# A change to a kernel

A Trainium2 kernel in Tile. Each change is traced through the code before it is run; then its result is given, and at the end why.

## The inputs

From the reference program:

~~~python
D_MODEL = 1024
BATCH = 1
SEQ = 512
DEPTH = 2
CTX_LEN = 256
GRID_W = 64
A_WIDTH = 512
A_GROUPS = 4
CHUNK = 128
B_HEADS = 8
B_QK_DIM = 64
B_V_DIM = 2 * B_QK_DIM
B_WIDTH = B_HEADS * B_V_DIM
QK_COLS = 2 * B_HEADS * B_QK_DIM
Q_BLOCK = 128
ROPE_THETA = 10000.0
C_WIDTH = 512
CONV_W = 3
N_BRANCH = 3
D_FF = 2816
EPS = 1e-6
A_U = 0
A_V = A_U + A_WIDTH
B_Q = A_V + A_WIDTH
B_K = B_Q + QK_COLS
B_V = B_K + QK_COLS
C_IN = B_V + B_WIDTH
GATE = C_IN + 3 * C_WIDTH
IN_COLS = GATE + N_BRANCH * D_MODEL
kernel_name = 'hybrid_sgu_diffattn_shortconv_dit'
_drawn_inputs = setup_inputs
def setup_inputs(seed: int = 0) -> dict:
    key = jax.random.key(seed)
    ks = jax.random.split(key, 32)
    D = D_MODEL
    def nrm(k, shape, scale):
        return jax.random.normal(k, shape, jnp.float32) * scale
    return {
        'x': nrm(ks[0], (BATCH, SEQ, D), 1.0),
        'c': nrm(ks[1], (BATCH, D), 1.0),
        'ctx': nrm(ks[2], (BATCH, CTX_LEN, D), 1.0),
        'c_ctx': nrm(ks[3], (D,), 1.0),
        'ada_w': nrm(ks[4], (DEPTH, D, 6 * D), 0.5 * D ** -0.5),
        'ada_b': nrm(ks[5], (DEPTH, 6 * D), 0.02),
        'norm1_g': 1.0 + nrm(ks[6], (DEPTH, D), 0.02),
        'norm2_g': 1.0 + nrm(ks[7], (DEPTH, D), 0.02),
        'w_in': nrm(ks[8], (DEPTH, D, IN_COLS), D ** -0.5),
        'sgu_ln_g': 1.0 + nrm(ks[9], (DEPTH, A_WIDTH), 0.02),
        'sgu_w': nrm(ks[10], (DEPTH, A_GROUPS, CHUNK, CHUNK), CHUNK ** -0.5),
        'sgu_b': 1.0 + nrm(ks[11], (DEPTH, A_GROUPS, CHUNK), 0.02),
        'q_norm_g': 1.0 + nrm(ks[12], (DEPTH, B_QK_DIM), 0.02),
        'k_norm_g': 1.0 + nrm(ks[13], (DEPTH, B_QK_DIM), 0.02),
        'lam_q1': nrm(ks[14], (DEPTH, B_QK_DIM), 0.1),
        'lam_k1': nrm(ks[15], (DEPTH, B_QK_DIM), 0.1),
        'lam_q2': nrm(ks[16], (DEPTH, B_QK_DIM), 0.1),
        'lam_k2': nrm(ks[17], (DEPTH, B_QK_DIM), 0.1),
        'subln_g': 1.0 + nrm(ks[18], (DEPTH, B_V_DIM), 0.02),
        'conv_w': nrm(ks[19], (DEPTH, CONV_W, C_WIDTH), CONV_W ** -0.5),
        'w_br_a': nrm(ks[20], (DEPTH, A_WIDTH, D), A_WIDTH ** -0.5),
        'w_br_b': nrm(ks[21], (DEPTH, B_WIDTH, D), B_WIDTH ** -0.5),
        'w_br_c': nrm(ks[22], (DEPTH, C_WIDTH, D), C_WIDTH ** -0.5),
        'w_out': nrm(ks[23], (DEPTH, D, D), D ** -0.5),
        'ffn_up': nrm(ks[24], (DEPTH, D, 2 * D_FF), D ** -0.5),
        'ffn_conv_w': nrm(ks[25], (DEPTH, CONV_W, 2 * D_FF), CONV_W ** -0.5),
        'ffn_conv_b': nrm(ks[26], (DEPTH, 2 * D_FF), 0.02),
        'ffn_down': nrm(ks[27], (DEPTH, D_FF, D), D_FF ** -0.5),
    }
def setup_inputs(seed=0):
    import zlib
    import numpy as np
    out = dict(_drawn_inputs(seed))
    spreads = {}
    factors = {'norm1_g': 4.613,
     'norm2_g': 17.838,
     'sgu_ln_g': 50.845,
     'sgu_b': 50.054,
     'q_norm_g': 32.15,
     'k_norm_g': 27.687,
     'lam_q1': 3.558,
     'lam_k1': 11.266,
     'lam_q2': 3.613,
     'lam_k2': 4.852,
     'subln_g': 200.0,
     'ffn_conv_b': 21.031}
    for name, (base, spread) in spreads.items():
        noise = np.random.default_rng([zlib.crc32(name.encode()), seed]).standard_normal(out[name].shape)
        drawn = base * np.exp(spread * noise) if base else spread * noise
        out[name] = __import__('jax').numpy.asarray(drawn.astype(out[name].dtype))
    for name, factor in factors.items():
        out[name] = (out[name] * factor).astype(out[name].dtype)
    return out
~~~

## The kernel

This version passes the check below. Parts that the changes do not touch are left out, as marked.

~~~python
import math
from contextlib import ExitStack
from itertools import islice
import numpy as np
import concourse.bass as bass
import concourse.tile as tile
from concourse import mybir
from concourse.masks import make_identity
F32 = mybir.dt.float32
F32R = mybir.dt.float32r
I32 = mybir.dt.int32
AF = mybir.ActivationFunctionType
ALU = mybir.AluOpType
AX = mybir.AxisListType
PSUM = bass.MemoryType.PSUM
DRAM = bass.MemoryType.DRAM
NL, NC, T, D = 512, 256, 768, 1024
NH, QD, VD = 8, 64, 128
FF = 2816
NFT = FF // 128
EPS = 1e-6
GROUPS = [(0, 8), (8, 16), (16, 22)]
C_U, C_VS, C_Q, C_K, C_V, C_C, C_G = 0, 512, 1024, 2048, 3072, 4096, 5632
PC_ADAB, PC_N1, PC_N2, PC_CW, PC_FW, PC_FB, PC_SUB, PC_LNG = 0, 48, 56, 64, 76, 208, 252, 253
PC_N = 257
RW_QG, RW_KG, RW_QS, RW_KS, RW_LAM, RW_N = 0, 64, 128, 192, 256, 512
N_HALF = 2 * (NH * 3 + 12 + 4 + 4 + 24 + 8 + 8 + 8 + 44 + 24)
N_ADA = 8 * 24
N_LAST = 3
def weave(*gens):
    act = [[g, 0.0, float(tot)] for g, tot in gens]
    while act:
        act.sort(key=lambda e: e[1] / e[2])
        e = act[0]
        try:
            e[1] += next(e[0])
        except StopIteration:
            act.remove(e)
class Stream:
    def __init__(self, nc, dram, pool, rbufs, sbufs):
        self.nc, self.dram, self.pool = nc, dram, pool
        self.rbufs, self.sbufs = rbufs, sbufs
        self.lo_eng = nc.vector
        self.keys, self.loaded, self.split = [], 0, 0
        self.raw, self.hl = {}, {}
    def load_to(self, n):
        n = min(n, N_HALF)
        while self.loaded < n:
            i = self.loaded
            t = self.pool.tile([128, 1024], F32, tag="wraw", bufs=self.rbufs, name="wraw")
            self.nc.sync.dma_start(t, self.dram[i])
            self.raw[i] = t
            self.loaded += 1
    def split_to(self, n):
        n = min(n, N_HALF)
        while self.split < n:
            i = self.split
            self.load_to(i + 1)
            raw = self.raw.pop(i)
            hi = self.pool.tile([128, 1024], F32R, tag="whi", bufs=self.sbufs, name="whi")
            lo = self.pool.tile([128, 1024], F32R, tag="wlo", bufs=self.sbufs, name="wlo")
            self.nc.scalar.copy(hi, raw)
            self.lo_eng.tensor_tensor(lo, raw, hi.bitcast(F32), ALU.subtract)
            self.hl[i] = (hi, lo)
            self.split += 1
    def take(self, *key, ahead=1):
        i = len(self.keys)
        self.keys.append(key)
        self.split_to(i + 1 + ahead)
        self.load_to(i + 1 + ahead + self.rbufs)
        return self.hl.pop(i)
    def ahead(self):
        i = len(self.keys) + 2
        self.split_to(i)
        self.load_to(i + self.rbufs)
class Raw:
    def __init__(self, nc, dram, pool, bufs):
        self.nc, self.dram, self.pool, self.bufs, self.limit = nc, dram, pool, bufs, 0
        self.keys, self.loaded, self.raw = [], 0, {}
    def load_to(self, n):
        while self.loaded < min(n, self.limit):
            i = self.loaded
            t = self.pool.tile([128, 512], F32, tag="araw", bufs=self.bufs, name="araw")
            self.eng.dma_start(t, self.dram[i])
            self.raw[i] = t
            self.loaded += 1
    def start(self, pool, chunks, bufs, eng):
        self.eng = eng
        self.pool, self.bufs = pool, bufs
        self.limit = len(self.keys) + 8 * chunks
        self.load_to(len(self.keys) + min(bufs, 2))
    def take(self, *key):
        i = len(self.keys)
        self.keys.append(key)
        self.load_to(i + 1)
        return self.raw.pop(i)
class Net:
    def __init__(self, tc, d, out):
        self.tc, self.nc, self.d, self.out = tc, tc.nc, d, out
        self.later, self.pre = [], {}
        self.np = 0
    def rsqrt(self, pool, v, n, tag):
        y = pool.tile([128, n], F32, tag=tag + "y", bufs=1, name="rsy")
        t = pool.tile([128, n], F32, tag=tag + "t", bufs=1, name="rst")
        nv = pool.tile([128, n], F32, tag=tag + "n", bufs=1, name="rsn")
        self.rsqrt_in(y, v, t, nv)
        return y
    def rsqrt_in(self, y, v, t, nv):
        nc = self.nc
        nc.vector.tensor_scalar(y.bitcast(I32), v.bitcast(I32), 1, None, ALU.logical_shift_right)
        nc.vector.tensor_scalar(y.bitcast(I32), y.bitcast(I32), -1, 0x5F3759DF, ALU.mult, ALU.add)
        nc.vector.tensor_scalar(nv, v, -0.5, None, ALU.mult)
        for _ in range(3):
            nc.vector.tensor_tensor(t, y, y, ALU.mult)
            nc.vector.tensor_tensor(t, t, nv, ALU.mult)
            nc.vector.scalar_tensor_tensor(y, t, 1.5, y, ALU.add, ALU.mult)
    def split(self, hi, lo, x):
        self.nc.scalar.copy(hi, x)
        self.nc.vector.tensor_tensor(lo, x, hi.bitcast(F32), ALU.subtract)
    def gemm(self, w, ks, xs, segs, pss, c0=0, first=True, last=True):
        nc = self.nc
        hi, lo = w
        n = len(ks)
        for i, k in enumerate(ks):
            hh = hi[:, (c0 + k) * 128:(c0 + k + 1) * 128]
# ... lines 126 to 133 left out
    def fm(self, key, ks=None, xs=None, segs=None, w=None, c0=0, ahead=True):
        if key in self.pre:
            self.flush()
            return self.pre.pop(key)
        segs = segs or self.segs
        w = w or self.ws.take(*key)
        pss = [self.mm.tile([128, 512], F32, tag="mm", name="mm") for _ in segs]
        self.gemm(w, ks or list(range(8)), xs or self.h, segs, pss, c0)
        if ahead:
            self.ws.ahead()
            self.flush()
        return pss
    def flush(self):
        todo, self.later = self.later, []
        for f in todo:
            f()
    def ada_fin(self, cols, l, n):
        for s, c in enumerate(cols):
            self.nc.vector.tensor_tensor(self.mod[l][s][:, 4 * n:4 * n + 4], c,
                                         self.pc[l][:, PC_ADAB + 4 * n:PC_ADAB + 4 * n + 4], ALU.add)
    def ada_pe(self, l, n):
        nc = self.nc
        ps = self.ad.tile([128, 512], F32, tag="ad", name="ad")
        for q in range(8):
            raw = self.ast.take(l, n, q)
            nc.tensor.matmul(ps[0:2, :], lhsT=self.silu[:, q, :], rhs=raw, start=(q == 0), stop=(q == 7))
            self.ast.load_to(len(self.ast.keys) + self.ast.bufs)
            if q < 7:
                yield 1000
        rows = self.small.tile([2, 512], F32, tag="adarow", bufs=1, name="adarow")
        nc.scalar.copy(rows, ps[0:2, :])
        yield 1000
        def fin():
            pt = self.ad.tile([128, 512], F32, tag="ad", name="ad")
            for i in range(4):
                nc.tensor.transpose(pt[:, 2 * i:2 * i + 2], rows[:, i * 128:(i + 1) * 128], self.ident[0:2, 0:2])
            pv = pt[:, 0:8].rearrange("p (i s) -> p s i", s=2)
            self.ada_fin([pv[:, s, :] for s in range(2)], l, n)
        yield fin
    def ada_dve(self, l, n):
        nc = self.nc
        ns = 2 if l == 0 or n < 4 else 1
        acc = [self.ast.pool.tile([128, 512], F32, tag=f"aacc{s}", bufs=2, name="aacc") for s in range(ns)]
        for q in range(8):
            raw = self.ast.take(l, n, q)
            for s in range(ns):
                sc = self.silu[:, q, s:s + 1]
                if q == 0:
                    nc.vector.tensor_scalar(acc[s], raw, sc, None, ALU.mult)
                else:
                    nc.vector.scalar_tensor_tensor(acc[s], raw, sc, acc[s], ALU.mult, ALU.add)
            self.ast.load_to(len(self.ast.keys) + self.ast.bufs)
            yield 500 * ns
        def fin():
            pt = self.ad.tile([128, 512], F32, tag="ad", name="ad")
            for s in range(ns):
                for i in range(4):
                    nc.tensor.matmul(pt[:, 4 * s + i:4 * s + i + 1], lhsT=acc[s][:, i * 128:(i + 1) * 128],
                                     rhs=self.ones[:, 0:1], start=True, stop=True)
            self.ada_fin([pt[:, 4 * s:4 * s + 4] for s in range(ns)], l, n)
        yield fin
    def ada_chunks(self, f, lst):
        pend = None
        for l, n in lst:
            for i, r in enumerate(f(l, n)):
                if pend and i == 1:
                    pend()
                    pend = None
                if callable(r):
                    pend = r
                else:
                    yield r
        if pend:
            pend()
        yield 500
    def scales(self, l, which):
        nc = self.nc
        g = self.pc[l][:, (PC_N1, PC_N2)[which]:(PC_N1, PC_N2)[which] + 8]
        b0 = 24 * which
        res = []
        for s in range(2 if l == 0 or which == 0 else 1):
            a = self.small.tile([128, 8], F32, tag=f"A{s}", bufs=2, name="acol")
            nc.vector.scalar_tensor_tensor(a, self.mod[l][s][:, b0 + 8:b0 + 16], 1.0, g, ALU.add, ALU.mult)
            res.append((a, self.mod[l][s][:, b0:b0 + 8]))
        return res
    def sq_acc(self, pool, k, x, o, m):
        nc = self.nc
        if k == 0:
            if o == 0:
                self.acc = pool.tile([128, T], F32, tag="nacc", bufs=1, name="nacc")
            nc.scalar.activation(self.acc[:, o:o + m], x, AF.Square)
        else:
            s = pool.tile([128, T], F32, tag="nsq", bufs=2, name="nsq")
            nc.scalar.activation(s[:, o:o + m], x, AF.Square)
            nc.vector.tensor_tensor(self.acc[:, o:o + m], self.acc[:, o:o + m], s[:, o:o + m], ALU.add)
    def norm_stat(self, o, m):
        nc = self.nc
        nb = m // 128
        ps = self.ad.tile([128, 512], F32, tag="ad", name="st")
        for b in range(nb):
            nc.tensor.matmul(ps[:, b * 128:(b + 1) * 128], lhsT=self.acc[:, o + b * 128:o + (b + 1) * 128],
                             rhs=self.ones, start=True, stop=True)
        v = self.small.tile([128, nb], F32, tag=f"nv{nb}", bufs=2, name="nv")
        nc.vector.tensor_scalar(v, ps.rearrange("p (b c) -> p b c", c=128)[:, 0:nb, 0], 1.0 / D, EPS, ALU.mult, ALU.add)
        return self.rsqrt(self.small, v, nb, f"n{nb}")
    def norm_rows(self, dst, r, m):
        nc = self.nc
        ps = self.ad.tile([128, 512], F32, tag="ad", name="st")
        for b in range(m // 128):
            nc.tensor.matmul(ps[:, b * 128:(b + 1) * 128], lhsT=r[:, b:b + 1].to_broadcast([128, 128]),
                             rhs=self.ident, start=True, stop=True)
        nc.scalar.copy(dst, ps[:, :m])
    def norm_h(self):
        self.h = []
        for k in range(8):
            hh = self.slots.tile([128, T], F32R, tag=f"H{2 * k}", name="hh")
            hl = self.slots.tile([128, T], F32R, tag=f"H{2 * k + 1}", name="hl")
            self.h.append((hh, hl))
    def norm_apply(self, tmp, sc, xs, rb, seg):
        nc = self.nc
        o, m, s = seg
        a, b = sc[s]
        def scaled(k):
            t = tmp()[:, :m]
            nc.vector.scalar_tensor_tensor(t, xs[k], a[:, k:k + 1], rb, ALU.mult, ALU.mult)
            return t
# ... lines 260 to 267 left out
    def parts(self):
        return [(0, 512, 0), (512, 256, 1)] if len(self.segs) == 2 else [(0, 256, 0), (256, 256, 0)]
    def boundary(self, pool, l, which, xt, pkeys, segs, tail=None, xb=None, tmpb=None):
        parts = self.parts()
# ... lines 272 to 274 left out
        tmp = lambda: pool.tile([128, T], F32, tag="nsq", bufs=2, name="nt")
        rb = pool.tile([128, T], F32, tag="rb", bufs=1, name="rb")
# ... lines 277 to 279 left out
        if tail:
            tkeys, ks, xs, resid = tail
            lo_eng, self.ws.lo_eng = self.ws.lo_eng, self.nc.gpsimd
            ws = [self.ws.take(*key, ahead=0 if i else len(tkeys) - 1) for i, key in enumerate(tkeys)]
            m0 = 8 - len(tkeys)
            for i, w in enumerate(ws):
                ps = self.mm.tile([128, 512], F32, tag="mm", name="mm")
                self.gemm(w, ks, xs, [parts[0]], [ps])
                resid(m0 + i, parts[0], ps)
            for i, w in enumerate(ws):
                ps = self.mm.tile([128, 512], F32, tag="mm", name="mm")
# ... lines 291 to 305 left out
        for k in range(8):
            for i, key in enumerate(pkeys):
                if k == 0:
                    ws.append(self.ws.take(*key, ahead=0))
                    pss.append([self.mm.tile([128, 512], F32, tag="mm", name="mm")])
# ... lines 311 to 322 left out
        if both:
            if len(segs) == 2:
                for p in pss:
                    p.append(self.mm.tile([128, 512], F32, tag="mm", name="mm"))
# ... lines 327 to 336 left out
    def attn_load(self, l):
        nc = self.nc
        rl = self.slots.tile([128, T], F32, tag="A7", name="rl")
        nc.gpsimd.dma_start(rl[:, 0:RW_N], self.d["rows"][l:l + 1, :].to_broadcast([128, RW_N]))
        cs = self.slots.tile([128, T], F32, tag="B0", name="cs")[:, 0:512].rearrange("p (i b c) -> p i b c", i=2, b=4)
        nc.gpsimd.dma_start(cs, self.d["rope"])
        return rl, cs
    def attn_setup(self, l, pool, rl, cs):
        nc = self.nc
        row = rl[:, 0:RW_N]
        self.cosg = pool.tile([128, 2, 8, 64], F32, tag="cosg", name="cosg")
        self.sing = pool.tile([128, 2, 8, 64], F32, tag="sing", name="sing")
        self.gqk = pool.tile([128, 2, 64], F32, tag="gqk", name="gqk")
# ... lines 350 to 361 left out
        ls = pool.tile([128, 2], F32, tag="ls", name="ls")
        nc.vector.tensor_reduce(ls, lt, AX.X, ALU.add)
        nc.scalar.activation(ls, ls, AF.Exp)
        self.neglam = self.small.tile([128, 1], F32, tag="neglam", bufs=2, name="neglam")
        lam_init = 0.8 - 0.6 * math.exp(-0.3 * l)
        nc.vector.tensor_scalar(self.neglam, ls[:, 1:2], ls[:, 0:1], -lam_init, ALU.subtract, ALU.add)
    def qk_proj(self, l, h, pool, st):
# ... lines 369 to 371 left out
        zs = pool.tile([128, 2, 6, 128], F32, tag="zs", bufs=1, name="zs")
        ss = pool.tile([128, 3, 8], F32, tag="ss", bufs=1, name="ss")
        def stats(c):
            q0 = 0 if l == 0 or c < 2 else 1
            sq = pool.tile([128, 2, 256], F32, tag="rt", bufs=2, name="sq")
            nc.scalar.activation(sq[:, q0:], zs[:, q0:, 2 * c:2 * c + 2, :].rearrange("p q b c -> p q (b c)"), AF.Square)
            nc.vector.tensor_reduce(ss[:, c, 4 * q0:], sq[:, q0:].rearrange("p q (s c) -> p (q s) c", c=64), AX.X, ALU.add)
        for b in range(6 if l == 0 else 4):
            ps = self.mm.tile([128, 512], F32, tag="mm", name="mm")
# ... lines 381 to 396 left out
        if l == 1:
            ps = self.mm.tile([128, 512], F32, tag="mm", name="mm")
# ... lines 399 to 408 left out
            kc = pool.tile([128, 2, 4, 64], F32, tag="ry", bufs=2, name="kc").rearrange("p q s c -> p (q s c)")[:, :256]
            nc.scalar.copy(kc, ps[:, :256])
            yield 1300
            pt = self.mm.tile([128, 512], F32, tag="mm", name="mmT")
# ... lines 413 to 418 left out
    def qk_norm(self, l, h, pool, st):
        nc = self.nc
        ssf = st["ss"].rearrange("p c s -> p (c s)")
        if l == 1:
            nc.vector.memset(ssf[:, 16:20], 1.0)
        nc.vector.tensor_scalar(ssf, ssf, 1.0 / QD, EPS, ALU.mult, ALU.add)
        st["r"] = self.rsqrt(pool, ssf, 24, "qk")
    def qk_rope(self, l, c, pool, st):
# ... lines 427 to 432 left out
        yt = pool.tile([128, 2, 4, 64], F32, tag="ry", bufs=2, name="ry")
        y = yt[:, q0:]
        if c < 2:
            t2 = pool.tile([128, 2, 4, 64], F32, tag="rt", bufs=2, name="rt")
# ... lines 437 to 444 left out
        if q0 == 0:
            qs = pool.tile([128, 4, 192], F32R, tag="qs", bufs=2, name="qs")
# ... lines 447 to 449 left out
        ks = pool.tile([128, 4, 128], F32R, tag="ks", bufs=2, name="ks")
# ... lines 451 to 453 left out
    def qk_tr(self, l, h, pool, st):
        nc = self.nc
        qT = pool.tile([128, 2, 2, T], F32R, tag="qT", bufs=1, name="qT")
        kT = [self.slots.tile([128, T], F32R, tag=f"B{1 + a}", name="kT") for a in range(2)]
        st["rope", 1] = self.qk_rope(l, 1, pool, st)
        yield 1500
        for c in range(3):
            qs, ks = st.pop(("rope", c))
            t0 = c * 256
            for v in range(3):
                if v < 2 and c == 2 and l == 1:
                    continue
                pt = self.mm.tile([128, 512], F32R, tag="mm", name="mmT")
# ... lines 467 to 480 left out
    def v_proj(self, l, h, pool, st):
        nc = self.nc
        w = self.ws.take("v", l, h)
        zv = self.slots.tile([128, T], F32, tag="B0", name="zv")
        for o, m, _ in ((0, 512, 0), (512, 256, 1)):
            ps = self.mm.tile([128, 512], F32, tag="mm", name="mm")
# ... lines 487 to 495 left out
    def v_tr(self, l, h, pool, st):
        nc = self.nc
        zv = st["zv"]
        vh = pool.tile([128, 6, 128], F32R, tag="vh", bufs=1, name="vh")
        vl = pool.tile([128, 6, 128], F32R, tag="vl", bufs=1, name="vl")
        st["vh"], st["vl"] = vh, vl
        for b0, nb in ((0, 4), (4, 2)):
            pt = self.mm.tile([128, 512], F32, tag="mm", name="mmT")
# ... lines 504 to 509 left out
    def c_fill(self, l, pool, scr):
# ... lines 511 to 514 left out
        def half(b, i, evac):
# ... lines 516 to 521 left out
            for o, m, _ in segs:
                ps = self.mm.tile([128, 512], F32, tag="mm", name="mm")
# ... lines 524 to 530 left out
        def mul(dst):
            def f(o, m, ps):
                nc.vector.tensor_tensor(dst[:, o:o + m], dst[:, o:o + m], ps[:, :m], ALU.mult)
            return f
        ps = {}
        def first(i):
            ps[i] = self.slots.tile([128, T], F32, tag=("A4", "A5", "B7", "B7")[i], name="cp")
            return half(1, i, lambda o, m, q: nc.scalar.copy(ps[i][:, o:o + m], q[:, :m]))
# ... lines 539 to 542 left out
        for i in range(4):
# ... lines 544 to 547 left out
            c = pool().tile([128, T], F32, tag="cc", bufs=1, name="cc")
# ... lines 549 to 551 left out
    def scores(self, pool, st, t0, k0, nk):
        nc = self.nc
        mn = self.small.tile([128, 2], F32, tag="mn", bufs=2, name="mn")
        sm = self.small.tile([128, 2], F32, tag="sm", bufs=2, name="sm")
        p, ss = [], []
        for a in range(2):
            if a == 0 or nk > 512:
                s = self.sp.tile([128, 1024], F32, tag="S", name="S")
# ... lines 560 to 568 left out
        for a in range(2):
            if nk > 256:
                nc.vector.tensor_reduce(mn[:, a:a + 1], ss[a], AX.X, ALU.min)
            if self.np % 3 < 2:
                pa = self.slots.tile([128, T], F32, tag=f"B{3 + 2 * (self.np % 3) + a}", name="pa")
            else:
                pa = pool.tile([128, T], F32, tag=f"p{a}", bufs=1, name="pa")
# ... lines 576 to 580 left out
    def combine(self, p, sm, nk):
        nc = self.nc
        rc = self.small.tile([128, 2], F32, tag="rc", bufs=2, name="rc")
        nc.vector.reciprocal(rc, sm)
        c1 = self.small.tile([128, 1], F32, tag="c1", bufs=2, name="c1")
        nc.vector.tensor_scalar(p[0][:, :nk], p[0][:, :nk], rc[:, 0:1], None, ALU.mult)
        nc.vector.tensor_tensor(c1, rc[:, 1:2], self.neglam, ALU.mult)
        nc.vector.scalar_tensor_tensor(p[1][:, :nk], p[1][:, :nk], c1, p[0][:, :nk], ALU.mult, ALU.add)
        return p[1]
    def to_at(self, st, a, nk, j, pool):
        nc = self.nc
        if j == 0:
            st["ah"] = pool.tile([128, 6, 256], F32R, tag="ah", bufs=1, name="ah")
            st["al"] = pool.tile([128, 6, 256], F32R, tag="al", bufs=1, name="al")
        for b0 in range(0, nk // 128, 4):
            nb = min(4, nk // 128 - b0)
            pt = self.mm.tile([128, 512], F32, tag="mm", name="mmT")
# ... lines 598 to 604 left out
    def av(self, st, kt0, nkt, yb, t0):
        nc = self.nc
        po = self.mm.tile([128, 512], F32, tag="mm", name="mmT")
        for i in range(nkt):
            vh, vl = st["vh"][:, kt0 + i, :], st["vl"][:, kt0 + i, :]
            nc.tensor.matmul(po[:, :256], lhsT=vh, rhs=st["ah"][:, i, :], start=(i == 0), stop=False)
            nc.tensor.matmul(po[:, :256], lhsT=vh, rhs=st["al"][:, i, :], start=False, stop=False)
            nc.tensor.matmul(po[:, :256], lhsT=vl, rhs=st["ah"][:, i, :], start=False, stop=(i == nkt - 1))
        nc.scalar.copy(yb[:, t0:t0 + 256], po[:, :256])
    def attn(self, l, h, pool, st):
        yb = self.slots.tile([128, T], F32, tag=f"A{h}", name="yb")
# ... lines 616 to 634 left out
    def subln(self, l, pool):
# ... lines 636 to 640 left out
        zsel = pool.tile([128, T], F32R, tag="yk", name="zsel")
        nc.vector.memset(zsel.bitcast(F32)[:, 0:256], 0.0)
        nc.vector.memset(zsel.bitcast(F32)[:, 127:128], 1.0)
        def square(h):
            q = self.slots.tile([128, T], F32, tag=("B6", "B7")[h % 2], name="ssq")
            nc.scalar.activation(q[:, :n], self.yb[h][:, :n], AF.Square)
            hi = pool.tile([128, T], F32R, tag="yk", name="sqh")
            lo = pool.tile([128, T], F32R, tag="yk", name="sql")
            self.split(hi[:, :n], lo[:, :n], q[:, :n])
            sq[h] = hi, lo
# ... lines 651 to 653 left out
        pss = [self.ad.tile([128, 512], F32, tag="ad", name="ssum") for _ in segs]
# ... lines 655 to 662 left out
        v, y, t, nv = [pool.tile([128, T], F32, tag="yk", name="srs") for _ in range(4)]
# ... lines 664 to 666 left out
        rh = pool.tile([128, T], F32R, tag="yk", name="rh")
        rl = pool.tile([128, T], F32R, tag="yk", name="rl")
        self.split(rh[:, :n], rl[:, :n], y[:, :n])
        yield 5000
        for h in range(8):
            sel = self.identr[:, h:h + 1].to_broadcast([128, 128])
            for o, m, _ in segs:
                ps = self.mm.tile([128, 512], F32, tag="mm", name="mm")
# ... lines 675 to 679 left out
    def conv(self, dst, src, w, bias, segs, srcs=None):
        nc = self.nc
        for i, (o, m, _) in enumerate(segs):
            s = src[:, o:o + m] if srcs is None else srcs[i][:, :m]
            if bias is None:
                nc.scalar.activation(dst[:, o:o + m], s, AF.Identity, scale=w[1])
            else:
                nc.scalar.activation(dst[:, o:o + m], s, AF.Identity, scale=w[1], bias=bias)
            nc.vector.scalar_tensor_tensor(dst[:, o + 1:o + m], s[:, :m - 1], w[0], dst[:, o + 1:o + m],
                                           ALU.mult, ALU.add)
            nc.vector.scalar_tensor_tensor(dst[:, o:o + m - 1], s[:, 1:], w[2], dst[:, o:o + m - 1],
                                           ALU.mult, ALU.add)
    def load_c(self, l, pool, scr):
# ... lines 693 to 695 left out
        for i in range(4):
            c = self.slots.tile([128, T], F32, tag=f"B{i}", name="cl")
# ... lines 698 to 700 left out
        for i in range(4):
            c = cl[i]
            yh = pool.tile([128, T], F32R, tag="yk", name="yh")
            yl = pool.tile([128, T], F32R, tag="yk", name="yl")
# ... lines 705 to 707 left out
    def branch_a(self, l, pool):
# ... lines 709 to 713 left out
        wst = pool.tile([128, 4, 128], F32, tag="wst", name="wst")
        nc.gpsimd.dma_start(wst, self.d["wst"][l])
        bb = pool.tile([128, 4, 128], F32, tag="bb", name="bb")
        nc.gpsimd.dma_start(bb, self.d["sgub"][l:l + 1].to_broadcast([128, 4, 128]))
        vg = []
        for i in range(4):
            pv = self.fm(("vs", l, i))
            v = self.slots.tile([128, T], F32, tag=f"B{i}", name="vg")
# ... lines 722 to 725 left out
        vt = pool.tile([128, 6, 512], F32, tag="vt", name="vt")
        mv = pool.tile([128, 6, 2], F32, tag="mv", name="mv")
        self.ya = []
        us = {}
        def ugate(g):
            pu = self.fm(("u", l, g))
            u = self.slots.tile([128, T], F32, tag=("B4", "B5")[g % 2], name="ug")
            for (o, m, _), ps in zip(segs, pu):
                nc.scalar.activation(u[:, o:o + m], ps[:, :m], AF.Gelu_apprx_tanh)
            us[g] = u
        ugate(0)
        yield 7800
        for b in range(nb):
            pt = self.mm.tile([128, 512], F32, tag="mm", name="mm")
# ... lines 740 to 742 left out
            st6 = pool.tile([128, 6], F32, tag="st6", bufs=2, name="st6")
            nc.vector.bn_stats(st6, vt[:, b, :])
            nc.vector.bn_aggr(mv[:, b, :], st6)
        ve = pool.tile([128, nb], F32, tag="ve", name="ve")
# ... lines 747 to 752 left out
        for g in range(4):
            mx = self.slots.tile([128, T], F32, tag=("B6", "B7")[g % 2], name="mx")
            lng = pc[:, PC_LNG + g:PC_LNG + g + 1]
            for o, m, _ in segs:
                ps = self.mm.tile([128, 512], F32, tag="mm", name="mm")
# ... lines 758 to 765 left out
            yh = pool.tile([128, T], F32R, tag="yk", name="yh")
            yl = pool.tile([128, T], F32R, tag="yk", name="yl")
# ... lines 768 to 778 left out
    def gate(self, l, b, j, pool):
        nc = self.nc
        pg = self.fm(("g", l, b, j))
        s = pool.tile([128, T], F32, tag="t1", bufs=2, name="sg")
        for (o, m, _), ps in zip(self.segs, pg):
            nc.scalar.activation(s[:, o:o + m], ps[:, :m], AF.Sigmoid)
        return s
    def merge_ac(self, l, pool):
        nc = self.nc
        segs = self.segs
        n = sum(s[1] for s in segs)
        self.mp = []
        for j in range(8):
            sa = self.gate(l, 0, j, pool)
            yield 7800
            w = self.ws.take("wac", l, j)
            pa = self.fm(None, ks=[0, 1, 2, 3], xs=self.ya, w=w, c0=0)
            mp = self.slots.tile([128, T], F32, tag=f"B{j}", name="mp")
            for (o, m, _), ps in zip(segs, pa):
                nc.vector.tensor_tensor(mp[:, o:o + m], sa[:, o:o + m], ps[:, :m], ALU.mult)
            pcx = self.fm(None, ks=[0, 1, 2, 3], xs=self.yc, w=w, c0=4)
            yield 7800
            sc = self.gate(l, 2, j, pool)
            for (o, m, _), ps in zip(segs, pcx):
                nc.vector.tensor_tensor(sc[:, o:o + m], sc[:, o:o + m], ps[:, :m], ALU.mult)
            nc.gpsimd.tensor_tensor(mp[:, :n], mp[:, :n], sc[:, :n], ALU.add)
            self.mp.append(mp)
            yield 7800
    def merge_b(self, l, pool):
        nc = self.nc
        segs = self.segs
        n = sum(s[1] for s in segs)
        ybs = []
        for h in range(8):
            yh = pool.tile([128, T], F32R, tag="yk", name="ybh")
            yl = pool.tile([128, T], F32R, tag="yk", name="ybl")
            self.split(yh[:, :n], yl[:, :n], self.yb[h][:, :n])
            ybs.append((yh, yl))
        self.m = []
        for j in range(8):
            sb = self.gate(l, 1, j, pool)
            yield 7800
            pb = self.fm(("wb", l, j), xs=ybs)
            for (o, m, _), ps in zip(segs, pb):
                nc.vector.tensor_tensor(sb[:, o:o + m], sb[:, o:o + m], ps[:, :m], ALU.mult)
            nc.gpsimd.tensor_tensor(sb[:, :n], sb[:, :n], self.mp[j][:, :n], ALU.add)
            mh = self.slots.tile([128, T], F32R, tag=f"A{j}", name="mh")
            ml = self.slots.tile([128, T], F32R, tag=f"B{j}", name="ml")
            self.split(mh[:, :n], ml[:, :n], sb[:, :n])
            self.m.append((mh, ml))
            yield 7800
    def residual(self, dst, x, ps, g, j, seg):
        _, m, s = seg
        self.nc.vector.scalar_tensor_tensor(dst, ps[:, :m], self.mod[self.l][s][:, g + j:g + j + 1], x,
                                            ALU.mult, ALU.add)
    def w_out(self, l, pool, xt):
        def resid(j, p, ps):
            x = xt[j][:, p[0]:p[0] + p[1]]
            self.residual(x, x, ps, 16, j, p)
            self.sq_acc(pool, j, x, *p[:2])
        for j in range(8 - N_LAST):
            po = self.fm(("wo", l, j), xs=self.m)
            for s, ps in zip(self.segs, po):
                resid(j, s, ps)
        return [("wo", l, j) for j in range(8 - N_LAST, 8)], list(range(8)), self.m, resid
    def ffn(self, l, pool, resid):
        nc = self.nc
        segs = self.segs
        n = sum(s[1] for s in segs)
        pc = self.pc[l]
        for gi, (j0, j1) in enumerate(GROUPS):
            act = []
            for j in range(j0, j1):
                cs = []
                for v in range(2):
                    pu = self.fm(("up", l, v, j))
                    c = pool.tile([128, T], F32, tag=f"c{v}", bufs=2, name="cv")
                    f = NFT * v + j
                    self.conv(c, None, [pc[:, PC_FW + 44 * q + f:PC_FW + 44 * q + f + 1] for q in range(3)],
                              pc[:, PC_FB + f:PC_FB + f + 1], segs, pu)
                    cs.append(c)
                    if v == 0:
                        self.later.append(lambda c=c: nc.scalar.activation(c[:, :n], c[:, :n], AF.Silu))
                        yield 7800
                def glu(cs=cs, i=j - j0):
                    nc.gpsimd.tensor_tensor(cs[1][:, :n], cs[1][:, :n], cs[0][:, :n], ALU.mult)
                    ah = self.slots.tile([128, T], F32R, tag=f"A{i}", name="ah")
                    al = self.slots.tile([128, T], F32R, tag=f"B{i}", name="al")
                    self.split(ah[:, :n], al[:, :n], cs[1][:, :n])
                    act.append((ah, al))
                if j < j1 - 1:
                    self.later.append(glu)
                else:
                    glu()
                yield 7800
            ks = list(range(j1 - j0))
            for mt in range(8 - N_LAST if gi == 2 and l == 0 else 8):
                pd = self.fm(("dn", l, gi, mt), ks=ks, xs=act)
                for s, ps in zip(segs, pd):
                    resid(mt, s, ps, gi == 2)
                yield 7800
        self.tail = [("dn", l, gi, mt) for mt in range(8 - N_LAST, 8)], ks, act, lambda *a: resid(*a, True)
    def run(self):
        tc, nc, d = self.tc, self.nc, self.d
        S_FULL, S_LAT = ((0, 512, 0), (512, 256, 1)), ((0, 512, 0),)
        def psum_all():
            es = ExitStack()
            self.ad = es.enter_context(tc.tile_pool(name="ad", bufs=2, space=PSUM))
            self.mm = es.enter_context(tc.tile_pool(name="mm", bufs=6, space=PSUM))
            return es
        def run(g):
            for _ in g:
                pass
        with tc.tile_pool(name="const", bufs=1) as const, tc.tile_pool(name="w", bufs=1) as wp, \
                tc.tile_pool(name="slots", bufs=1) as slots, tc.tile_pool(name="scr", bufs=1, space=DRAM) as scr:
            self.slots, self.small = slots, const
            cc = const.tile([128, 8, 2], F32, name="cc")
            nc.scalar.dma_start(cc, d["cc"])
            self.silu = const.tile([128, 8, 2], F32, name="silu")
            nc.scalar.activation(self.silu, cc, AF.Silu)
            self.ws = Stream(nc, d["w"], wp, 2, 3)
            self.ast = Raw(nc, d["ada"], None, 0)
            self.ident = const.tile([128, 128], F32, name="ident")
            make_identity(nc, self.ident)
            self.identr = const.tile([128, 128], F32R, name="identr")
            nc.scalar.copy(self.identr, self.ident)
            self.ones = const.tile([128, 128], F32, name="ones")
            nc.vector.memset(self.ones, 1.0)
            self.pc, self.mod = [], []
            for l in range(2):
                t = const.tile([128, PC_N], F32, name=f"pc{l}")
                nc.scalar.dma_start(t, d["pcol"][l])
                self.pc.append(t)
                self.mod.append([const.tile([128, 48], F32, name=f"mod{l}{s}") for s in range(2)])
            xscr = scr.tile([8, 128, NL], F32, name="xscr")
            cscr = self.cscr = scr.tile([4, 128, T], F32, name="cscr")
            self.yb = [None] * 8
            xpool = tc.tile_pool(name="x0", bufs=1)
            xp = xpool.__enter__()
            xt = []
            mmp = psum_all()
            def load_x():
                t = xp.tile([128, T], F32, tag=f"x{len(xt)}", name="x")
                nc.sync.dma_start(t, d["xT"][len(xt)])
                xt.append(t)
            self.ast.start(xp, 4, 14, nc.sync)
            for k in range(4):
                self.ast.load_to(3 * k + 3)
                load_x()
            ada0 = self.ada_chunks(self.ada_pe, [(0, n) for n in range(4)])
            for k in range(8):
                for _ in range(3):
                    next(ada0)
                if len(xt) < 8:
                    load_x()
                for o, m, _ in S_FULL:
                    self.sq_acc(xp, k, xt[k][:, o:o + m], o, m)
            self.ws.load_to(2)
            self.segs = S_FULL
            self.ws.split_to(2)
            run(ada0)
            tabs = self.attn_load(0)
            tail = xb = None
            ada_m = {0: [(0, n) for n in range(4, 12)], 1: [(1, n) for n in range(4, 12)]}
            ada_f = {0: [(1, n) for n in range(4)], 1: []}
            for l in range(2):
                segs = S_LAT if l else S_FULL
                ap = None
                gb = self.boundary(xp, l, 0, xt, [("c", l, b, i) for b, i in ((1, 0), (2, 0), (1, 1))], segs, tail, xb,
                                   lambda: ap.tile([128, 512], F32, tag="rt", bufs=2, name="nt"))
# ... lines 949 to 955 left out
                with tc.tile_pool(name="attn", bufs=1) as ap, tc.tile_pool(name="pmm", bufs=4, space=PSUM) as self.mm, \
                        tc.tile_pool(name="ps", bufs=2, space=PSUM) as self.sp:
                    self.ws.lo_eng = nc.gpsimd
                    st = [dict() for _ in range(8)]
                    def fill(count):
                        while count:
                            g = next(cgen, None)
                            if g is None:
                                return
                            yield from g
                            count -= 1
                    chalf = 7800 if l == 0 else 5200
                    def project(h):
                        yield from self.qk_proj(l, h, ap, st[h])
                        vp = self.v_proj(l, h, ap, st[h])
                        yield next(vp)
                        self.qk_norm(l, h, ap, st[h])
                        yield next(vp)
                        yield next(vp)
                        st[h]["rope", 0] = self.qk_rope(l, 0, ap, st[h])
                        yield from vp
                    def turn(h, count):
                        weave((self.qk_tr(l, h, ap, st[h]), 6800), (fill(count), count * chalf))
                        run(self.v_tr(l, h, ap, st[h]))
# ... lines 980 to 996 left out
                self.subg = const.tile([128, 1], F32, tag="subg", bufs=1, name="subg")
                nc.vector.tensor_scalar(self.subg, self.pc[l][:, PC_SUB:PC_SUB + 1], 1.0 - lam_init, None, ALU.mult)
                with tc.tile_pool(name="yk", bufs=16) as yk:
                    class PP:
                        def __init__(self, tmp):
                            self.tmp = tmp
                        def tile(self, shape, dt, tag=None, bufs=None, name=None):
                            if tag == "yk":
                                return yk.tile(shape, dt, tag=tag, name=name)
                            return self.tmp.tile(shape, dt, tag=tag, bufs=bufs or 1, name=name)
                    with tc.tile_pool(name="tmpa", bufs=1) as tmp:
                        pp = PP(tmp)
                        weave((self.branch_a(l, pp), 62000), (self.subln(l, pp), 17000))
                    with tc.tile_pool(name="tmpb", bufs=1) as tmp:
                        pp = PP(tmp)
                        def merge():
                            yield from self.merge_ac(l, pp)
                            yield from self.merge_b(l, pp)
                        self.ast.start(tmp, len(ada_m[l]), 3, nc.gpsimd)
                        weave((merge(), 312000), (self.ada_chunks(self.ada_dve, ada_m[l]), 9000 * len(ada_m[l]) + 1000))
                xpool = tc.tile_pool(name=f"x{l + 1}", bufs=1)
                xp = xpool.__enter__()
                xt = []
                n = sum(s[1] for s in self.segs)
                for k in range(8):
                    t = xp.tile([128, T], F32, tag=f"x{k}", name="x")
                    nc.gpsimd.dma_start(t[:, :n], d["xT"][k] if l == 0 else xscr[k])
                    xt.append(t)
                tail = self.w_out(l, xp, xt)
                self.boundary(xp, l, 1, xt, [("up", l, 0, 0), ("up", l, 1, 0), ("up", l, 0, 1)], self.segs, tail)
                with tc.tile_pool(name="ff", bufs=1) as fp:
                    xb = []
                    def resid(mt, s, ps, last, l=l):
                        o, m, _ = s
                        x = y = xt[mt][:, o:o + m]
                        if last and l == 0 and o:
                            if not xb:
                                for tag in ("A6", "B6", "B7"):
                                    t = slots.tile([128, T], F32, tag=tag, name="xb")
# ... lines 1036 to 1038 left out
                        if last and l == 0:
                            if o == 0:
                                nc.sync.dma_start(xscr[mt], x)
                            self.sq_acc(xp, mt, y, o, m)
                        elif last:
                            nc.sync.dma_start(self.out[mt], x)
                    self.ast.start(fp, len(ada_f[l]), 3, nc.gpsimd)
                    weave((self.ffn(l, fp, resid), 530000),
                          (self.ada_chunks(self.ada_dve, ada_f[l]), 10000 * len(ada_f[l]) + 1000))
                tail = self.tail
            mmp.close()
            xpool.__exit__(None, None, None)
        assert len(self.ws.keys) == N_HALF and len(self.ast.keys) == N_ADA, (len(self.ws.keys), len(self.ast.keys))
def build(nc, shapes):
    d = {n: nc.dram_tensor(n, s, F32, kind="ExternalInput").ap() for n, s in shapes.items()}
    out = nc.dram_tensor("outT", (8, 128, NL), F32, kind="ExternalOutput").ap()
    with tile.TileContext(nc) as tc:
        net = Net(tc, d, out)
        with tc.manual_schedule():
            net.run()
    return net
SHAPES = {
    "w": (N_HALF, 128, 1024), "ada": (N_ADA, 128, 512), "cc": (128, 8, 2), "xT": (8, 128, T),
    "pcol": (2, 128, PC_N), "rows": (2, RW_N), "rope": (128, 2, 4, 64), "wst": (2, 128, 4, 128), "sgub": (2, 4, 128),
}
def d_perm():
    return np.array([a * 32 + s * 16 + f for s in range(2) for a in range(2) for f in range(16)])
def rope_tables():
    tok = np.arange(NL)
    pos = np.stack([tok // 64, tok % 64], 1).astype(np.float32)
    inv = (np.float32(10000.0) ** (-np.arange(16, dtype=np.float32) / np.float32(16))).astype(np.float32)
    ang = (pos[:, :, None] * inv).reshape(NL, 32).astype(np.float64)
    cos, sin = np.cos(ang).astype(np.float32), np.sin(ang).astype(np.float32)
    c = np.concatenate([cos, cos], 1)
    s = np.concatenate([-sin, sin], 1)
    t = np.stack([c, s], 0).reshape(2, 4, 128, 64)
    return np.ascontiguousarray(t.transpose(2, 0, 1, 3))
def ktile(a):
    k, n = a.shape[0] // 128, a.shape[1]
    return a.reshape(k, 128, n).transpose(1, 0, 2).reshape(128, k * n)
def half_of(key, x):
# ... lines 1080 to 1082 left out
    if kind == "qk":
        h, part = key[2], key[3]
        cols = np.concatenate([b + a * 512 + h * 64 + dp for b in (C_Q, C_K) for a in range(2)])
        return ktile(w[part * 512:(part + 1) * 512][:, cols])
    if kind == "v":
        return ktile(w[:, C_V + key[2] * 128:C_V + (key[2] + 1) * 128])
    if kind == "c":
        c0 = C_C + key[2] * 512 + key[3] * 128
        return ktile(w[:, c0:c0 + 128])
    if kind == "vs":
        c0 = C_VS + key[2] * 128
        return ktile(w[:, c0:c0 + 128])
    if kind == "u":
        c0 = C_U + key[2] * 128
        return ktile(w[:, c0:c0 + 128])
    if kind == "g":
        c0 = C_G + key[2] * 1024 + key[3] * 128
        return ktile(w[:, c0:c0 + 128])
    if kind == "wac":
        j = key[2]
        return np.concatenate([ktile(x["w_br_a"][l][:, j * 128:(j + 1) * 128]),
                               ktile(x["w_br_c"][l][:, j * 128:(j + 1) * 128])], 1)
    if kind == "wb":
        return ktile(x["w_br_b"][l][:, key[2] * 128:(key[2] + 1) * 128])
    if kind == "wo":
        return ktile(x["w_out"][l][:, key[2] * 128:(key[2] + 1) * 128])
    if kind == "up":
        c0 = key[2] * FF + key[3] * 128
        return ktile(x["ffn_up"][l][:, c0:c0 + 128])
    assert kind == "dn"
    j0, j1 = GROUPS[key[2]]
    return ktile(x["ffn_down"][l][j0 * 128:j1 * 128, key[3] * 128:(key[3] + 1) * 128])
def cols(a):
    return a.reshape(-1, 128).T
def layout(x, net):
    f = np.float32
    ar = {}
    wt = np.zeros(SHAPES["w"], f)
    for i, key in enumerate(net.ws.keys):
        t = half_of(key, x)
        wt[i, :, :t.shape[1]] = t
    ar["w"] = wt
    ad = np.zeros(SHAPES["ada"], f)
    for i, (l, n, q) in enumerate(net.ast.keys):
        ad[i] = x["ada_w"][l][q * 128:(q + 1) * 128, n * 512:(n + 1) * 512]
    ar["ada"] = ad
    ar["cc"] = np.stack([x["c"][0], x["c_ctx"]], 0).reshape(2, 8, 128).transpose(2, 1, 0)
    ar["xT"] = np.concatenate([x["x"][0], x["ctx"][0]], 0).T.reshape(8, 128, T)
    dp = d_perm()
    sw = np.concatenate([dp[32:], dp[:32]])
# ... lines 1133 to 1143 left out
def kernel(**inputs):
    import concourse.bacc as bacc
    from concourse.bass_utils import run_bass_kernel_spmd
    x = {n: np.asarray(a) for n, a in inputs.items()}
    nc = bacc.Bacc("TRN2", target_bir_lowering=False, num_devices=1)
    net = build(nc, SHAPES)
    r = run_bass_kernel_spmd(nc, [layout(x, net)], core_ids=[0])
    o = r.results[0]["outT"]
    return np.ascontiguousarray(o.reshape(D, NL).T).reshape(1, NL, D)
~~~

## The check

Each version is built for the chip and then run in the instruction-level simulator with its race detector on. The run must end, and the outputs must be finite and agree with the reference within bounds. A version can fail by a data race, a semaphore race, a deadlock, NaN or inf, wrong values, a read of memory that it has not written, or a refusal by the build. The simulator fills memory that was never written with NaN and refuses most reads of bytes that still belong to an earlier tile. Tile gives a tile its slot at its first write; tiles of one tag take their slots in the order in which the code first writes them, while other ready work may be reordered; a deadlock over slots is found when the kernel is built.

## Change 1, to the kernel above

~~~diff
--- before.py
+++ after.py
@@ -25,7 +25,7 @@
 PC_N = 257
 RW_QG, RW_KG, RW_QS, RW_KS, RW_LAM, RW_N = 0, 64, 128, 192, 256, 512
 N_HALF = 2 * (NH * 3 + 12 + 4 + 4 + 24 + 8 + 8 + 8 + 44 + 24)
-N_ADA = 8 * 24
+N_ADA = 4 * 24
 N_LAST = 3
 def weave(*gens):
     act = [[g, 0.0, float(tot)] for g, tot in gens]
@@ -80,14 +80,14 @@
     def load_to(self, n):
         while self.loaded < min(n, self.limit):
             i = self.loaded
-            t = self.pool.tile([128, 512], F32, tag="araw", bufs=self.bufs, name="araw")
+            t = self.pool.tile([128, 1024], F32, tag="araw", bufs=self.bufs, name="araw")
             self.eng.dma_start(t, self.dram[i])
             self.raw[i] = t
             self.loaded += 1
     def start(self, pool, chunks, bufs, eng):
         self.eng = eng
         self.pool, self.bufs = pool, bufs
-        self.limit = len(self.keys) + 8 * chunks
+        self.limit = len(self.keys) + 4 * chunks
         self.load_to(len(self.keys) + min(bufs, 2))
     def take(self, *key):
         i = len(self.keys)
@@ -155,9 +155,12 @@
         nc = self.nc
         ps = self.ad.tile([128, 512], F32, tag="ad", name="ad")
         for q in range(8):
-            raw = self.ast.take(l, n, q)
+            if q % 2 == 0:
+                two = self.ast.take(l, n, q // 2)
+            raw = two[:, q % 2 * 512:q % 2 * 512 + 512]
             nc.tensor.matmul(ps[0:2, :], lhsT=self.silu[:, q, :], rhs=raw, start=(q == 0), stop=(q == 7))
-            self.ast.load_to(len(self.ast.keys) + self.ast.bufs)
+            if q % 2:
+                self.ast.load_to(len(self.ast.keys) + self.ast.bufs)
             if q < 7:
                 yield 1000
         rows = self.small.tile([2, 512], F32, tag="adarow", bufs=1, name="adarow")
@@ -175,15 +178,18 @@
         ns = 2 if l == 0 or n < 4 else 1
         acc = [self.ast.pool.tile([128, 512], F32, tag=f"aacc{s}", bufs=2, name="aacc") for s in range(ns)]
         for q in range(8):
-            raw = self.ast.take(l, n, q)
+            if q % 2 == 0:
+                two = self.ast.take(l, n, q // 2)
+            raw = two[:, q % 2 * 512:q % 2 * 512 + 512]
             for s in range(ns):
                 sc = self.silu[:, q, s:s + 1]
                 if q == 0:
                     nc.vector.tensor_scalar(acc[s], raw, sc, None, ALU.mult)
                 else:
                     nc.vector.scalar_tensor_tensor(acc[s], raw, sc, acc[s], ALU.mult, ALU.add)
-            self.ast.load_to(len(self.ast.keys) + self.ast.bufs)
-            yield 500 * ns
+            if q % 2:
+                self.ast.load_to(len(self.ast.keys) + self.ast.bufs)
+            yield 1000
         def fin():
             pt = self.ad.tile([128, 512], F32, tag="ad", name="ad")
             for s in range(ns):
@@ -921,9 +927,9 @@
                 t = xp.tile([128, T], F32, tag=f"x{len(xt)}", name="x")
                 nc.sync.dma_start(t, d["xT"][len(xt)])
                 xt.append(t)
-            self.ast.start(xp, 4, 14, nc.sync)
+            self.ast.start(xp, 4, 7, nc.sync)
             for k in range(4):
-                self.ast.load_to(3 * k + 3)
+                self.ast.load_to(k + 2)
                 load_x()
             ada0 = self.ada_chunks(self.ada_pe, [(0, n) for n in range(4)])
             for k in range(8):
@@ -1012,7 +1018,7 @@
                         def merge():
                             yield from self.merge_ac(l, pp)
                             yield from self.merge_b(l, pp)
-                        self.ast.start(tmp, len(ada_m[l]), 3, nc.gpsimd)
+                        self.ast.start(tmp, len(ada_m[l]), 2, nc.gpsimd)
                         weave((merge(), 312000), (self.ada_chunks(self.ada_dve, ada_m[l]), 9000 * len(ada_m[l]) + 1000))
                 xpool = tc.tile_pool(name=f"x{l + 1}", bufs=1)
                 xp = xpool.__enter__()
@@ -1042,7 +1048,7 @@
                             self.sq_acc(xp, mt, y, o, m)
                         elif last:
                             nc.sync.dma_start(self.out[mt], x)
-                    self.ast.start(fp, len(ada_f[l]), 3, nc.gpsimd)
+                    self.ast.start(fp, len(ada_f[l]), 2, nc.gpsimd)
                     weave((self.ffn(l, fp, resid), 530000),
                           (self.ada_chunks(self.ada_dve, ada_f[l]), 10000 * len(ada_f[l]) + 1000))
                 tail = self.tail
@@ -1058,7 +1064,7 @@
             net.run()
     return net
 SHAPES = {
-    "w": (N_HALF, 128, 1024), "ada": (N_ADA, 128, 512), "cc": (128, 8, 2), "xT": (8, 128, T),
+    "w": (N_HALF, 128, 1024), "ada": (N_ADA, 128, 1024), "cc": (128, 8, 2), "xT": (8, 128, T),
     "pcol": (2, 128, PC_N), "rows": (2, RW_N), "rope": (128, 2, 4, 64), "wst": (2, 128, 4, 128), "sgub": (2, 4, 128),
 }
 def d_perm():
@@ -1124,7 +1130,7 @@
     ar["w"] = wt
     ad = np.zeros(SHAPES["ada"], f)
     for i, (l, n, q) in enumerate(net.ast.keys):
-        ad[i] = x["ada_w"][l][q * 128:(q + 1) * 128, n * 512:(n + 1) * 512]
+        ad[i] = ktile(x["ada_w"][l][q * 256:(q + 1) * 256, n * 512:(n + 1) * 512])
     ar["ada"] = ad
     ar["cc"] = np.stack([x["c"][0], x["c_ctx"]], 0).reshape(2, 8, 128).transpose(2, 1, 0)
     ar["xT"] = np.concatenate([x["x"][0], x["ctx"][0]], 0).T.reshape(8, 128, T)
~~~

### Trace

1. The diff in order.
- `N_ADA` goes from 192 to 96.
- `Raw.load_to`: an `araw` tile becomes [128,1024] F32, 4096 B per partition instead of 2048.
- `Raw.start`: the limit grows by `4 * chunks`.
- `ada_pe` and `ada_dve`: a take happens on even q only, `raw` is a 512-column half of `two`, and the refill happens on odd q only.
- `ada_dve` yields 1000 where it yielded `500 * ns`.
- First start: `bufs` 14 to 7, and the prologue calls `load_to(k + 2)`.
- The merge and ffn starts: `bufs` 3 to 2.
- `SHAPES["ada"]` becomes (96,128,1024).
- `layout` packs with `ktile` over 256 rows.

2. Counts. The first start covers chunks (0,0..3): 4·4 = 16 keys. `ada_m[0]` has 8 chunks: 32, total 48. `ada_f[0]` has 4: 16, total 64. `ada_m[1]` has 8: 32, total 96. `ada_f[1]` is empty. The closing assert compares `len(self.ast.keys)` with 96 and holds. Each start finds `loaded` equal to `len(keys)`, since the limit stops loads at 16, 48, 64 and 96 and every loaded tile is taken. So no tile loaded into one pool is taken after that pool closes.

3. Does the packed data match what is consumed? For key (l,n,1), `ktile` receives rows 256..511 and columns n·512..n·512+511. It reshapes to (2,128,512), transposes to (128,2,512) and flattens to (128,1024). Columns 0..511 are rows 256..383, and 512..1023 are rows 384..511. In the kernel q=2 takes key index 1 and uses `two[:, 0:512]` with `silu[:, 2, :]`, which are rows 2·128..383. q=3 uses columns 512..1023, rows 384..511. At q=0, columns 0..511 hold rows 0..127; at q=7, key 3's second half holds rows 896..1023. `q % 2 * 512` parses as (q%2)·512. `ktile` is a module function defined before `layout` is called, and its result fits `ad[i]`'s (128,1024). The values agree.

4. Slots in the prologue. `start` loads min(7,2) = 2 tiles. The loop calls `load_to` with 2, 3, 4, 5, so five tiles occupy five of seven slots. In `ada_pe`, q=0 takes tile 0 and q=1 reads its second half; then `load_to(1 + 7)` loads tiles 5, 6, 7. Tile 7 reuses tile 0's slot. Could the DMA overwrite tile 0 too soon? Both matmuls on tile 0 precede that DMA in code order, so Tile makes it wait for them.
Middle: after q=5 of chunk 1, keys = 7, `load_to(14)` loads tile 13 into tile 6's slot, whose second reader was just issued. Last: the limit of 16 ends loading, and takes of 9..15 find loaded tiles.
At q=7 the refill still runs, being outside the `q < 7` test.

5. Can sync-queue order make a cycle? A refill waits on matmuls issued earlier in code, and those need older `araw` loads, which precede it on the same queue. Later x loads queue behind it, and no earlier matmul needs them. `ada0` still yields 8 times per chunk plus one, 33 in all; the loop calls `next` 24 times, so no StopIteration arises.

6. Slots at two buffers. In the merge of l=0, `start` loads tiles 16 and 17. q=0 and q=1 read tile 16; then keys = 17 and `load_to(19)` loads tile 18 into tile 16's slot. Four vector instructions read tile 16, all before that write. Then q=2 takes tile 17, already loaded. A middle trip: keys = 30 after an odd q, `load_to(32)` loads tile 31 into tile 29's slot, while tile 30 waits for its take. The last take is tile 47; nothing further loads because the limit is 48. Two slots and two untaken tiles balance; a take on even q never triggers a load.
The refill DMA is on gpsimd, where merge additions also sit. Its wait is on earlier vector instructions, which depend only on still earlier code. Every edge points backward in code, so no slot cycle forms.

7. The generator structure. `ada_dve` still gives eight numeric yields and then `fin`. `ada_chunks` calls the pending `fin` at i=1, so the two `aacc` slots per tag work out: chunk 2's first write follows chunk 0's `fin`, run during chunk 1. With ns=1 (l=1, n≥4) the yield doubles to 1000, so this work spreads over the merge. Its total, 8·8000+500, stays near the stated 73000. Is `mod[1]` read too early? Chunks 4 and 5 feed `residual` in `w_out`, and the rest feed the second boundary; both come after `weave` returns, which drains every generator.

8. Space in `tmpb`: `araw` goes from 6144 to 8192 B. Adding bytes per partition, small tiles padded to 32:
- slots: H0..15, A0..7, B0..7 = 32·3072 = 98304.
- w: (2+3+3)·4096 = 32768.
- yk: 16·3072 = 49152.
- const, printed tiles: cc and silu 128; ident, identr, ones 1536; pc 2·1056 = 2112; mod 768; adarow 2048; A0, A1 128; nv4, nv2 128; six rsqrt columns 192; neglam, mn, sm, rc, c1 320; subg 32. Sum 7392.
- tmpb: t1 6144, aacc 8192, araw 8192. Sum 22528.
Total 210144. The Trainium skill's SBUF page gives about 208 KiB usable after the descriptor scratch, so about 2,700 B remain. Unprinted const tiles would need that much; the left-out lines are not shown, and the printed small tiles are tens of bytes each. The printed sum fits.

9. Other pools. The first xp keeps 7·4096 = 14·2048 = 28672, no growth. The ff pool holds c0, c1 12288, aacc 8192, araw 8192 = 28672. With the x pool's printed x, nsq, nacc, rb (36864) and the fixed 138464, that is 204000, well below the limit. For l=1, `ada_f[1]` is empty: `start` loads nothing, and `ada_chunks` yields 500 once.

10. Operand legality. The DMA copies [128,1024] to [128,1024] F32. The matmul's rhs is 512 F32 columns from SBUF, with output `ps[0:2, :]`, one 2 KiB bank as the skill's PSUM page requires; `start` at q=0 and `stop` at q=7 are unchanged. The vector instructions take a step-1 half tile starting at byte 0 or 2048, aligned for fp32, and `acc` in the same partitions. Both halves are written by one DMA before either read, so no unwritten byte is read.

11. Weighing. The riskiest new access is the second-half read of `two` after a yield, with only two slots behind it; `if q % 2:` closes it by holding the refill until that read is issued. The remaining exposure is the margin of about 2,700 B in `tmpb`, which depends partly on there being no large unprinted const tiles. The data, counts and order hold, so the forecast is that the version passes.

Verdict before the run: it passes the check (chance of passing: 88 in 100).

### Result

The version passed the check.

## Why change 1 passed

A near version deadlocked:

~~~text
DeadlockException: Deadlock detected!
Tile araw_8918 (needed by I-8919, InstDMACopy from kernel.py::84) is waiting for a slot of tag 'araw' (without tag= or offset=, a tile's tag is its name) of pool 'tmpb' (bufs=2); all of that tag's slots are held by araw_8773, araw_8853.
Tile wraw_9043 (needed by I-9044, InstDMACopy from kernel.py::51) is waiting for a slot of tag 'wraw' (without tag= or offset=, a tile's tag is its name) of pool 'w' (bufs=2); all of that tag's slots are held by wraw_8911, wraw_8974.
If the tiles on a line above must be live at the same time, raise bufs= for their tag or give some of them another tag.
  line 1153, in kernel: net = build(nc, SHAPES)
[cut]
~~~

From that version to this one:

~~~diff
--- before.py
+++ after.py
@@ -160,5 +160,6 @@
             raw = two[:, q % 2 * 512:q % 2 * 512 + 512]
             nc.tensor.matmul(ps[0:2, :], lhsT=self.silu[:, q, :], rhs=raw, start=(q == 0), stop=(q == 7))
-            self.ast.load_to(len(self.ast.keys) + self.ast.bufs)
+            if q % 2:
+                self.ast.load_to(len(self.ast.keys) + self.ast.bufs)
             if q < 7:
                 yield 1000
@@ -187,5 +188,6 @@
                 else:
                     nc.vector.scalar_tensor_tensor(acc[s], raw, sc, acc[s], ALU.mult, ALU.add)
-            self.ast.load_to(len(self.ast.keys) + self.ast.bufs)
+            if q % 2:
+                self.ast.load_to(len(self.ast.keys) + self.ast.bufs)
             yield 1000
         def fin():
~~~

The place most likely to break is the second half of `two`, read one `yield` after the first with `bufs` at 2 in the merge. In `ada_dve`, `if q % 2:` holds `load_to(len(self.ast.keys) + self.ast.bufs)` until that read is issued. At q=1, keys is 17, and tile 18 takes tile 16's slot after all four of its vector reads.

The near version also refilled on even q. There tile 18's DMA was written in code before the q=1 reads that release tile 16, while tile 17 held the other slot. The message shows the same pattern, without saying which trip it was: an `araw` of `tmpb` (bufs=2) waits while two earlier tiles hold both slots.

The rest of the cycle is likely, since the message gives no full chain. `weave` puts merge work between the two reads, and the DMA waits on the gpsimd queue ahead of gpsimd additions in that work. Vector work that depends on them would precede the second read. The waiting `wraw` fits as a further stall.

The deciding rule comes from code and message: under `tc.manual_schedule()`, with all of a tag's slots held, a slot must not be requested, ahead of work its holder needs, before the holder's last reader is issued. The build stopped, so nothing reached a chip.

The trace in hindsight. The forecast was right. Step 6 decided it: the refill falls after both halves are read, so tile 18 waits only on earlier vector instructions. Step 7 is false in "the rest feed the second boundary": `scales` with `b0 = 24` reads columns 24 to 39, chunks 6 to 9. Chunks 10 and 11 fill columns 40 to 47, which the printed lines of `scales` do not read; their use is not printed. The space sum of step 8 recounts to 210144 B with about 2,700 B left, and the pass settles that the build found room. Step 6's claim that every edge points backward partly rested on left-out lines; the pass settles for the build only that no slot cycle forms.

To carry over. When one loaded tile comes to serve several loop trips, check that the refill reusing its slot is issued only after the last of those reads, especially where a yield lets other queued work in between.
